# A change to a kernel

A Trainium2 kernel in raw Bass. Each change is traced through the code before it is run; then its result is given, and at the end why.

## The inputs

From the reference program:

~~~python
D_MODEL = 1024
BATCH = 1
SEQ = 256
DEPTH = 2
DEC_BATCH = 1
DEC_SEQ = 32
PAST_LEN = 256
CHUNK = 64
Q_BLOCK = 128
N_A_LAYERS = DEPTH // 2
N_B_LAYERS = DEPTH - N_A_LAYERS
MLA_HEADS = 12
QK_NOPE_DIM = 64
QK_ROPE_DIM = 32
V_HEAD_DIM = 64
Q_LORA = 384
KV_LORA = 256
ROPE_BASE = 10000.0
DIFF_HEADS = 6
DIFF_DIM = 64
MEM_LEN = 256
MEM_HEADS = 4
MEM_DIM = 64
MEM_WIDTH = MEM_HEADS * MEM_DIM
MAIN_WIDTH = MLA_HEADS * V_HEAD_DIM
MIX_WIDTH = MAIN_WIDTH + MEM_WIDTH
A_IN = Q_LORA + KV_LORA + QK_ROPE_DIM + MEM_WIDTH
B_Q = DIFF_HEADS * 2 * DIFF_DIM
B_IN = B_Q + MEM_WIDTH
B_V = DIFF_HEADS * 2 * DIFF_DIM
NUM_BUCKETS = 32
MAX_DISTANCE = 128
N_EXPERTS = 16
N_GROUPS = 4
EXPERTS_PER_GROUP = N_EXPERTS // N_GROUPS
TOP_K = 2
D_EXPERT = 512
DN_ALPHA = (2 * DEPTH) ** 0.25
DN_BETA = (8 * DEPTH) ** -0.25
EPS = 1e-6
kernel_name = 'yoco_mla_diffattn_grouped_moe_stream_step'
~~~

The reference program's inputs, by name, type and shape:

~~~text
x_prompt: float32 [1, 256, 1024]
x_sample: float32 [1, 32, 1024]
cache_mla_ckv: float32 [1, 1, 256, 256]
cache_mla_kpe: float32 [1, 1, 256, 32]
cache_diff_k: float32 [1, 256, 6, 2, 64]
cache_diff_v: float32 [1, 256, 6, 128]
cache_mem_k: float32 [2, 1, 256, 4, 64]
cache_mem_v: float32 [2, 1, 256, 4, 64]
mem_prompt: float32 [1, 256, 1024]
w_in_a: float32 [1, 1024, 928]
q_norm_g: float32 [1, 384]
kv_norm_g: float32 [1, 256]
w_uq: float32 [1, 384, 1152]
w_ukv: float32 [1, 256, 1536]
w_in_b: float32 [1, 1024, 1024]
w_kv_shared: float32 [1024, 1536]
lambda_q1: float32 [1, 64]
lambda_k1: float32 [1, 64]
lambda_q2: float32 [1, 64]
lambda_k2: float32 [1, 64]
diff_norm_g: float32 [1, 128]
rel_bias: float32 [32, 6]
w_mem_kv: float32 [2, 1024, 512]
w_out: float32 [2, 1024, 1024]
ln1_g: float32 [2, 1024]
ln1_b: float32 [2, 1024]
ln2_g: float32 [2, 1024]
ln2_b: float32 [2, 1024]
router_w: float32 [1024, 16]
router_bias: float32 [16]
expert_w_gate: float32 [2, 16, 1024, 512]
expert_w_up: float32 [2, 16, 1024, 512]
expert_w_down: float32 [2, 16, 512, 1024]
~~~

## The kernel

This version passes the check below. Parts that the changes do not touch are left out, as marked.

~~~python
import math
from contextlib import ExitStack
import numpy as np
import concourse.bass as bass
from concourse import mybir
F32 = mybir.dt.float32
I32 = mybir.dt.int32
U32 = mybir.dt.uint32
ALU = mybir.AluOpType
ACT = mybir.ActivationFunctionType
AX = mybir.AxisListType
D = 1024
SEQ, DEC, PAST, MEM = 256, 32, 256, 256
NT = SEQ + DEC
NK = SEQ + PAST + DEC
DEPTH = 2
CHUNK = 64
P = 128
KC = D // P
AH, NOPE, ROPE, VD = 12, 64, 32, 64
QKD = NOPE + ROPE
QL, KVL = 384, 256
BH, BD = 6, 64
BQ = BH * 2 * BD
MH, MD = 4, 64
MW = MH * MD
MAIN = AH * VD
A_IN = QL + KVL + ROPE + MW
NE, NG, EPG, FE = 16, 4, 4, 512
CAP = 64
PASSES = -(-NT // CAP)
PACK = 2 * NT
XGW = PACK + CAP
ROWS = NE * CAP
ALPHA = (2 * DEPTH) ** 0.25
EPS = 1e-6
MASKED = -1e30
LAM_INIT = 0.8 - 0.6 * math.exp(-0.3 * 1)
TOKS = [(0, P), (P, P), (2 * P, DEC)]
KEYS = [(0, P), (P, P), (2 * P, P), (3 * P, P), (4 * P, DEC)]
SAMPLE_KEY = SEQ
NSK = PAST + DEC
BIAS_D0 = SEQ + DEC - 1
BIAS_W = BIAS_D0 + P
BIAS_ROWS = P + 2
CONST = {}
_at = 0
for _name, _n in (("ident", P), ("ones", P), ("tri", P), ("cosq", NT), ("sinq", NT), ("rot", ROPE),
                  ("cost", 3 * 16), ("sint", 3 * 16), ("iota", PACK), ("rowbase", NE), ("tri4", EPG * EPG)):
    CONST[_name] = (_at, _n)
    _at += _n
CONST_W = _at
def shape_constants():
    c = np.zeros((P, CONST_W), np.float32)
    def put(name, rows, value):
        a, n = CONST[name]
        c[rows, a:a + n] = value
# ... lines 58 to 71 left out
    put("rot", slice(NOPE, QKD), rot)
    ct, st = np.zeros((3, P, half), np.float32), np.zeros((3, P, half), np.float32)
    for t, (a, n) in enumerate(TOKS):
        ct[t, :n], st[t, :n] = cos[a:a + n], sin[a:a + n]
    put("cost", slice(None), ct.transpose(1, 0, 2).reshape(P, -1))
    put("sint", slice(None), st.transpose(1, 0, 2).reshape(P, -1))
    put("iota", slice(None), np.arange(PACK))
    put("rowbase", slice(None), np.arange(NE) * CAP)
    put("tri4", slice(None), np.tril(np.ones((EPG, EPG)), -1).reshape(-1))
    d = np.arange(BIAS_W) - BIAS_D0
    n = np.abs(d)
    large = 8 + sum((n >= edge).astype(int) for edge in (12, 16, 23, 32, 46, 64, 91))
    bucket = np.where(d > 0, 16, 0) + np.where(n < 8, n, large)
    return c, (bucket[None, :] == np.arange(32)[:, None]).astype(np.float32)
def encoder_step(nc, ins, outs):
    ctx = ExitStack()
    with ctx:
        def sem(name):
            return ctx.enter_context(nc.semaphore(name))
        ARENA = 52900
        arena = ctx.enter_context(nc.sbuf_tensor("arena", [P, ARENA], F32))
        class Region:
            def __init__(self, start, end=ARENA):
                self.at, self.end = start, end
            def cut(self, *dims):
                n = int(np.prod(dims))
                v = arena[:, self.at:self.at + n]
                self.at += n
                assert self.at <= self.end, (self.at, self.end)
                if len(dims) == 2:
                    v = v.rearrange("p (a b) -> p a b", a=dims[0])
                elif len(dims) == 3:
                    v = v.rearrange("p (a b c) -> p a b c", a=dims[0], b=dims[1])
                return v
        SLOT = 4096
        base = Region(0)
        ring = [base.cut(SLOT) for _ in range(6)]
        x_tok = base.cut(3, D)
# ... lines 110 to 127 left out
        flag = ctx.enter_context(nc.sbuf_tensor("flag", [1, 1], I32))
        starts = ctx.enter_context(nc.sbuf_tensor("starts", [1, PASSES * NE], I32))
        out_row = ctx.enter_context(nc.sbuf_tensor("out_row", [P, 2 * 3], U32))
        def cst(name, rows=slice(0, P)):
            a, n = CONST[name]
            return const[rows, a:a + n]
        ident, ones, tri = cst("ident"), cst("ones"), cst("tri")
        Z = base.at
# ... lines 136 to 177 left out
        mem_raw1 = prob1_t[:, :, :].rearrange("p a b -> p (a b)").rearrange("p (s t w) -> p s t w", s=2, t=2)
        sq_tmp = Region(zk).cut(3, MAIN)
        head_ss = Region(zk + 3 * MAIN).cut(3, BH)
        zt = Region(ckv_at, ckv_at + 2 * NK)
        rel_tab, onehot, bias_row = zt.cut(BH), zt.cut(BIAS_W), zt.cut(BIAS_W)
        zm = Region(Z + 3 * D + 2 * D)
        xg_all = zm.cut(KC, XGW)
        pick = zm.cut(3, PACK)
        back = Region(Z + 5 * D).cut(2, 3, D)
        zm.at = max(zm.at, Z + 5 * D + 6 * D)
        xg = zm.cut(2, KC, CAP)
        hid = zm.cut(2, 256)
        hid_t = zm.cut(2, 2, P)
        y_out = zm.cut(2, 512)
        zr = Region(Z)
        act = zr.cut(2, 256)
# ... lines 194 to 217 left out
        bank = [ctx.enter_context(nc.psum_tensor(f"bank{i}", [P, 512], F32)) for i in range(8)]
        bias_dram = nc.dram_tensor("bias_rows", (BH, BIAS_ROWS, BIAS_W), F32, kind="Internal").ap()
        y_dram = nc.dram_tensor("expert_rows", (PASSES * ROWS, D), F32, kind="Internal").ap()
# ... lines 221 to 230 left out
        proj_ready = sem("proj_ready")
# ... lines 232 to 239 left out
        o_ready = sem("o_ready"); o_copied = sem("o_copied")
        lam_sum = sem("lam_sum"); lam_exp = sem("lam_exp")
        ss_ready = sem("ss_ready"); ss_root = sem("ss_root"); mix_ready = sem("mix_ready")
        var_ready = sem("var_ready"); var_root = sem("var_root"); ln_done = sem("ln_done")
        r_expd = sem("r_expd"); sel_ready = sem("sel_ready")
        pick_ready = sem("pick_ready"); starts_ready = sem("starts_ready")
        xg_ready = [sem(f"xg_ready{j}") for j in range(2)]
        gu_ready = [sem(f"gu_ready{j}") for j in range(2)]
        sig_ready = [sem(f"sig_ready{j}") for j in range(2)]
        h_ready = [sem(f"h_ready{j}") for j in range(2)]
        ht_ready = [sem(f"ht_ready{j}") for j in range(2)]
        ht_copied = [sem(f"ht_copied{j}") for j in range(2)]
        y_ready = [sem(f"y_ready{j}") for j in range(2)]
        y_copied = [sem(f"y_copied{j}") for j in range(2)]
        y_stored = [sem(f"y_stored{j}") for j in range(2)]
        dve_moe = sem("dve_moe")
        back_in = [sem(f"back_in{t}") for t in range(3)]
        OV = ("ov_w", "ov_xg", "ov_gu", "ov_sig", "ov_h", "ov_ht", "ov_htc", "ov_y", "ov_yc", "ov_st", "ov_dve")
        ov = [{n: sem(f"{n}_{l}") for n in OV} for l in range(DEPTH)]
        out_mem = sem("out_mem"); out_kv = sem("out_kv"); out_dk = sem("out_dk"); out_y = sem("out_y")
        RING0, RING = 5, 3
        stages = [
            ("bias", "v"), ("memx", "av" * 2), ("memkv", "av" * 2), ("x0", "vavav"), ("memt0", "av"),
            ("ckv", "aaa"), ("cq", "aaa"), ("qm", "av"), ("cqss", "a"), ("ckvt", "vav"), ("kpet", "vv"),
            ("v0", "av" * 5),
            ("kq0", "av" * 4 + "av" * 4), ("kq1", "av" * 4 + "av" * 4), ("kq2", "av" * 4 + "av" * 4),
            ("mixt0", "avava"), ("out0", "v" * 6), ("x1", "avava"), ("logit0", "a"), ("rank0", "v"), ("pack0", "av" * 8),
            ("x2", "avava"),
            ("kvs", "av" * 4 + "a"), ("qd", "av" * 4), ("kt1", "vavavav"), ("memt1", "av"),
            ("mixt1", "avava"), ("out1", "v" * 6), ("x3", "avava"), ("logit1", "a"), ("rank1", "v"), ("pack1", "av" * 8),
        ]
        job0, order = {}, ""
        for name, who in stages:
            job0[name] = len(order)
            order += who
        def emptied(n):
            return evac[order[n]], order[:n + 1].count(order[n])
        def ring_bank(n):
            return bank[RING0 + n % RING]
        def mine(name, who):
            a = job0[name]
            s = dict(stages)[name]
            return [(k, a + k) for k in range(len(s)) if s[k] == who]
        def job_end(name):
            return job0[name] + len(dict(stages)[name])
        steps = [[("mp", h) for h in range(MH)] + [("ms", 0)]
# ... lines 286 to 288 left out
        SEGS = {"mp": [(0, 256), (256, 512)], "ap": [(0, 128), (128, 384)], "dp": [(0, 128), (128, 384)]}
        BLOCKS = {"mp": [(0, 0, 0), (0, 1, 128), (1, 0, 256), (1, 1, 384)],
                  "ap": [(0, 0, 0), (1, 0, 128), (1, 1, 256)], "dp": [(0, 0, 0), (1, 0, 128), (1, 1, 256)]}
        NS = [len(s) for s in steps]
        def s_bank(n, m=0):
            return bank[((0, 1, 4), (5, 6, 7))[m][n % 3]]
        T_LAG, O_LAG = 2, 3
# ... lines 296 to 305 left out
        def wait_if(eng, s, value):
            if not isinstance(value, int) or value > 0:
                eng.wait_ge(s, value)
        class Own:
            def __init__(self, eng, own):
                self.eng, self.own, self.n, self.last = eng, own, {}, None
            def __call__(self, ins, s=None):
                s = self.own if s is None else s
                self.n[s.name] = self.n.get(s.name, 0) + 1
                ins.then_inc(s, 1)
                self.last = (s, self.n[s.name])
            def settle(self):
                self.eng.wait_ge(*self.last)
# ... lines 319 to 341 left out
            def half_loads(name, src, after):
                sp.wait_ge(proj_ready, job_end(after))
                v = src.rearrange("(p k) f -> p k f", k=KC)
                for i in range(2):
                    sp.dma_start(w_out[i], v[:, 4 * i:4 * i + 4, :]).then_inc(w_in[name], 16)
            def load_up(l, e, j, s):
                for u, name in enumerate(("expert_w_gate", "expert_w_up")):
                    src = ins[name][l][bass.ds(e, 1)].rearrange("o (p k) f -> (o p) k f", k=KC)
                    sp.dma_start(gu[j][:, u], src).then_inc(s, 16)
            def load_down(l, e, j, s):
                src = ins["expert_w_down"][l].rearrange("e (h p c) n -> e p h c n", h=2, c=2)
                for h in range(2):
                    sp.dma_start(dn[j][:, h], src[bass.ds(e, 1), :, h].rearrange("o p c n -> (o p) c n")).then_inc(s, 16)
            def experts(l, before_up0, before_down, before_up1):
                sp.wait_ge(proj_ready, job_end(before_up0))
                load_up(l, 0, 0, gu_in[0])
                sp.wait_ge(proj_ready, job_end(before_down))
                load_down(l, 0, 0, dn_in[0])
                load_down(l, 1, 1, dn_in[1])
                sp.wait_ge(proj_ready, job_end(before_up1))
                load_up(l, 1, 1, gu_in[1])
                with sp.Fori(1, NE // 2) as i:
                    for j in range(2):
                        sp.wait_ge(gu_ready[j], i + 8 * l)
                        load_up(l, 2 * i + j, j, gu_in[j])
                        sp.wait_ge(y_ready[j], i + 8 * l)
                        load_down(l, 2 * i + j, j, dn_in[j])
                sp.wait_ge(starts_ready, l + 1)
                more = sp.value_load(flag[0:1, 0:1], min_val=0, max_val=1)
                sp.wait_ge(y_ready[0], 8 * (l + 1))
                with sp.If(more > 0):
                    load_up(l, 0, 0, ov[l]["ov_w"])
                    load_down(l, 0, 0, ov[l]["ov_w"])
                    with sp.Fori(1, NE) as e:
                        sp.wait_ge(ov[l]["ov_y"], (PASSES - 1) * e)
                        load_up(l, e, 0, ov[l]["ov_w"])
                        load_down(l, e, 0, ov[l]["ov_w"])
                    sp.wait_ge(ov[l]["ov_y"], (PASSES - 1) * NE)
# ... lines 380 to 398 left out
            def skewed(first_query, heads, rows, cols):
                a = BIAS_D0 - first_query
                v = flat[heads, a:a + P * (BIAS_W - 1)].rearrange("h (q w) -> q h w", w=BIAS_W - 1)
                return v[0:rows, :, 0:cols]
# ... lines 403 to 421 left out
        def _(pe):
            mm, tr = nc.tensor.matmul, nc.tensor.transpose
            job = [0]
            def fill(name=None):
                n = job[0]
                if name:
                    assert job0[name] == n, (name, n, job0[name])
                if n >= RING:
                    pe.wait_ge(*emptied(n - RING))
                job[0] += 1
                return ring_bank(n)
            def to_features(name, src, ready, before):
                for t, (a, n) in enumerate(TOKS):
                    if ready is not None:
                        pe.wait_ge(ready, before + t + 1)
                    per = 4 if t < 2 else 8
                    for k0 in range(0, KC, per):
                        b = fill(name if t == 0 and k0 == 0 else None)
                        for k in range(per):
                            last = tr(b[:, k * n:(k + 1) * n], src[0:n, t, k0 + k::KC], ident[0:n, 0:n])
                        last.then_inc(proj_ready, 1)
# ... lines 443 to 550 left out
            def keys_queries(g):
# ... lines 552 to 561 left out
                for hh in range(4):
# ... lines 563 to 567 left out
                    last.then_inc(proj_ready, 1)
                    pe.wait_ge(*emptied(job[0] - 1))
                    b = fill()
                    mm(b[NOPE:QKD, 0:NT], cst("rot", slice(NOPE, QKD)), q_feat[NOPE:QKD, hh, :], start=True, stop=True,
                       tile_position=(64, 64)).then_inc(proj_ready, 1)
            def project_out(l):
                pe.wait_ge(w_in[f"out{l}"], 32)
                for t, (a, n) in enumerate(TOKS):
                    for c in range(2):
                        b = fill(f"out{l}" if (t, c) == (0, 0) else None)
                        if (t, c) == (0, 0):
                            pe.wait_ge(*emptied(job0[f"out{l}"] - 1))
                            pe.wait_ge(*emptied(job0[f"out{l}"] - 2))
                        for k in range(KC):
                            last = mm(b[0:n, :], x_feat[:, k, a:a + n], w_out[k // 4][:, k % 4, 512 * c:512 * (c + 1)],
                                      start=k == 0, stop=k == KC - 1)
                        last.then_inc(proj_ready, 1)
            def route(l):
                b = fill(f"logit{l}")
                pe.wait_ge(*emptied(job0[f"logit{l}"] - 1))
                pe.wait_ge(*emptied(job0[f"logit{l}"] - 2))
                for t, (a, n) in enumerate(TOKS):
                    for k in range(KC):
                        last = mm(b[0:n, NE * t:NE * (t + 1)], x_feat[:, k, a:a + n], router_w[:, k, :],
                                  start=k == 0, stop=k == KC - 1)
                last.then_inc(proj_ready, 1)
                b = fill(f"rank{l}")
                pe.wait_ge(sel_ready, l + 1)
                for t, (a, n) in enumerate(TOKS):
                    for u in range(t):
                        mm(b[0:n, NE * t:NE * (t + 1)], ones[:, 0:n], sel_any[:, NE * u:NE * (u + 1)],
                           start=u == 0, stop=False)
                    mm(b[0:n, NE * t:NE * (t + 1)], tri[0:n, 0:n], sel_any[0:n, NE * t:NE * (t + 1)],
                       start=t == 0, stop=True)
                for t, (a, n) in enumerate(TOKS):
                    last = mm(b[:, 3 * NE:4 * NE], ones[0:n, :], sel_any[0:n, NE * t:NE * (t + 1)],
                              start=t == 0, stop=t == 2)
                last.then_inc(proj_ready, 1)
                pe.wait_ge(pick_ready, l + 1)
                for k in range(KC):
                    for c in range(2):
                        b = fill(f"pack{l}" if (k, c) == (0, 0) else None)
                        for t, (a, n) in enumerate(TOKS):
                            last = mm(b[:, 0:NT], x_tok[0:n, t, k::KC], pick[0:n, t, NT * c:NT * (c + 1)],
                                      start=t == 0, stop=t == 2)
                        last.then_inc(proj_ready, 1)
            def expert_up(j):
                for k in range(KC):
                    for half in range(2):
                        last = mm(bank[j][64 * half:64 * half + 64, :].rearrange("p (u f) -> p u f", u=2),
                                  xg[:, j, k, :], gu[j][:, :, k, 256 * half:256 * half + 256],
                                  start=k == 0, stop=k == KC - 1, tile_position=(0, 64 * half))
                return last
            def expert_turn(j):
                for c in range(2):
                    last = tr(bank[2][:, P * c:P * c + P], hid[:, j, c::2], ident)
                return last
            def expert_down(j):
                for half in range(2):
                    for c in range(2):
                        for n in range(2):
                            last = mm(bank[3 + j][64 * n:64 * n + 64, :], hid_t[:, j, c, 64 * half:64 * half + 64],
                                          dn[j][:, half, c, 512 * n:512 * n + 512],
                                      start=(half, c) == (0, 0), stop=(half, c) == (1, 1), tile_position=(0, 64 * n))
                return last
            def experts(l):
                def up(i, j):
                    pe.wait_ge(gu_in[j], 32 * i + 256 * l + 32)
                    pe.wait_ge(xg_ready[j], i + 8 * l + 1)
                    expert_up(j).then_inc(gu_ready[j], 1)
                def down(i, j):
                    at = i + 8 * l
                    pe.wait_ge(h_ready[j], at + 1)
                    expert_turn(j).then_inc(ht_ready[j], 1)
                    pe.wait_ge(ht_copied[j], at + 1)
                    pe.wait_ge(dn_in[j], 32 * i + 256 * l + 32)
                    wait_if(pe, y_copied[j], at)
                    expert_down(j).then_inc(y_ready[j], 1)
                def pair(i, last=False):
                    up(i, 1)
                    down(i, 0)
                    if not last:
                        up(i + 1, 0)
                    down(i, 1)
                up(0, 0)
                pair(0)
                with pe.Fori(1, NE // 2 - 1) as i:
                    pair(i)
                pair(NE // 2 - 1, last=True)
                pe.wait_ge(starts_ready, l + 1)
                more = pe.value_load(flag[0:1, 0:1], min_val=0, max_val=1)
                with pe.If(more > 0):
                    o = ov[l]
                    with pe.Fori(0, NE) as e:
                        with pe.Fori(0, PASSES - 1) as q:
                            n = (PASSES - 1) * e + q
                            pe.wait_ge(o["ov_w"], 64 * e + 64)
                            pe.wait_ge(o["ov_xg"], n + 1)
                            expert_up(0).then_inc(o["ov_gu"], 1)
                            pe.wait_ge(o["ov_h"], n + 1)
                            expert_turn(0).then_inc(o["ov_ht"], 1)
                            pe.wait_ge(o["ov_htc"], n + 1)
                            expert_down(0).then_inc(o["ov_y"], 1)
            pe.wait_ge(const_in, 16)
            pe.wait_ge(bias_in, 32)
# ... lines 673 to 681 left out
            for l in range(2):
                pe.wait_ge(w_in[f"mem{l}"], 16)
                for t in range(2):
                    b = fill("memkv" if (l, t) == (0, 0) else None)
                    if (l, t) == (0, 0):
                        pe.wait_ge(*emptied(job0["memkv"] - 1))
                        pe.wait_ge(*emptied(job0["memkv"] - 2))
                    for k in range(KC):
                        last = mm(b[:, :], mem_feat_in[:, k, P * t:P * t + P], w_mem[l][:, k, :],
# ... lines 691 to 693 left out
            to_features("x0", x_tok, None, 0)
            pe.wait_ge(*emptied(job0["memkv"] + 1))
            pe.wait_ge(*emptied(job0["memkv"]))
            pe.wait_ge(smem_in, 32)
            for s, src in enumerate((mem_k0[:, 0], smem_k0)):
# ... lines 699 to 703 left out
            pe.wait_ge(w_in["ina"], 32)
            pe.wait_ge(*emptied(job0["x0"] + 4))
            pe.wait_ge(*emptied(job0["x0"] + 3))
            for t, (a, n) in enumerate(TOKS):
                b = fill("ckv" if t == 0 else None)
# ... lines 709 to 809 left out
        def _(ac):
            own = Own(ac, act_own)
            f = nc.scalar.activation
            def jobs(name):
                for k, n in mine(name, "a"):
                    ac.wait_ge(proj_ready, n + 1)
                    yield k, ring_bank(n)
            def out_of(ins):
                own(ins, evac["a"])
# ... lines 819 to 832 left out
            def copies(name, dst):
                for k, b in jobs(name):
                    d, s = dst(k, b)
                    out_of(nc.scalar.copy(d, s))
            def feat_dst(k, b):
                if k == 4:
                    return (x_feat[:, :, SEQ:NT], b[:, 0:KC * DEC].rearrange("p (k n) -> p k n", n=DEC))
                t, k0 = k // 2, 4 * (k % 2)
                return x_feat[:, k0:k0 + 4, P * t:P * t + P], b[:, :].rearrange("p (k n) -> p k n", n=P)
# ... lines 842 to 867 left out
            def attention(l):
                s0 = sum(NS[:l])
                def exps(n):
                    kind, h = steps[l][n]
                    b = s_bank(n)
                    ac.wait_ge(stats_ready, s0 + n + 1)
                    p = prob[:, n % 2, :] if l == 0 else prob1[:, n % 2].rearrange("p a b -> p (a b)")
                    if s0 + n >= 2:
                        ac.wait_ge(pt_ready, s0 + n - 1)
                    if kind in ("mp", "ap"):
                        for i, (a, z) in enumerate(SEGS[kind]):
                            last = f(p[:, a:z], b[:, a:z], ACT.Exp, bias=neg_max[:, n % 3, i:i + 1],
                                     accum_out=row_sum[:, n % 3, i:i + 1])
                            if i == 0:
                                own(last)
                    elif kind == "dp":
                        for m in range(2):
                            for i, (a, z) in enumerate(SEGS[kind]):
                                c = 2 * i + m
                                last = f(prob1[:, n % 2, m, a:z], prob1[:, n % 2, m, a:z], ACT.Exp,
                                         bias=neg_max[:, n % 3, c:c + 1], accum_out=row_sum[:, n % 3, c:c + 1])
                                if (m, i) != (1, 1):
                                    own(last)
                    else:
                        nk = MEM if kind == "ms" else NSK
                        src = p[:, 0:nk] if kind == "ds" else b[:, 0:nk]
                        last = f(p[:, 0:nk], src, ACT.Exp, bias=neg_max[:, n % 3, 0:1],
                                 accum_out=row_sum[:, n % 3, 0:1])
                    own(last, exp_done)
                def turned(n):
                    kind, h = steps[l][n]
                    ac.wait_ge(pt_ready, s0 + n + 1)
                    pt = (prob_t if l == 0 else prob1_t)[:, n % 2, :]
                    w = {"mp": 512, "ap": 384, "dp": 384}.get(kind, 2 * P)
                    last = nc.scalar.copy(pt[:, 0:w], bank[2][:, 0:w])
                    if kind in ("as", "ds"):
                        own(last)
                        last = nc.scalar.copy(pt[0:DEC, 2 * P:3 * P], bank[2][0:DEC, 2 * P:3 * P])
                    own(last, pt_copied)
                for n in range(NS[l] + T_LAG):
                    if l == 0 and n < NS[0] and n >= 5 and (n - 5) % 5 == 0:
                        keys_queries((n - 5) // 5)
                    if n < NS[l]:
                        exps(n)
                    if n >= T_LAG:
                        turned(n - T_LAG)
            def keys_queries(g):
                for k, b in jobs(f"kq{g}"):
                    hh = k // 2 % 4
                    if k < 8:
                        out_of(nc.scalar.copy(k_feat[0:NOPE, g % 2, hh, 0:NK // 2], b[0:NOPE, 0:NK // 2]))
                    else:
                        out_of(nc.scalar.mul(q_feat[0:QKD, hh, :], b[0:QKD, 0:NT], QKD ** -0.5))
            def roots(n):
                ac.wait_ge(var_ready, n + 1)
                own(f(rstd, mean_var[:, :, 1:2], ACT.Sqrt, bias=eps_col, scale=1.0), var_root)
            def act_expert(j):
                return f(act[:, j, :], bank[j][:, 0:256], ACT.Exp, scale=-1.0)
            def experts(l):
                def gate(i, j):
                    ac.wait_ge(gu_ready[j], i + 8 * l + 1)
                    act_expert(j).then_inc(sig_ready[j], 1)
                def store(i, j):
                    at = i + 8 * l
                    wait_if(ac, y_stored[j], 32 * i + 256 * l)
                    ac.wait_ge(y_ready[j], at + 1)
                    nc.scalar.copy(y_out[:, j, :], bank[3 + j][:, :]).then_inc(y_copied[j], 1)
                    ac.wait_ge(y_copied[j], at + 1)
                    for n in range(2):
                        ac.dma_start(y_dram[bass.ds(2 * CAP * i + CAP * j, CAP), 512 * n:512 * n + 512],
                                     y_out[64 * n:64 * n + 64, j, :]).then_inc(y_stored[j], 16)
                def pair(i, last=False):
                    gate(i, 1)
                    store(i, 0)
                    if not last:
                        gate(i + 1, 0)
                    store(i, 1)
                gate(0, 0)
                pair(0)
                with ac.Fori(1, NE // 2 - 1) as i:
                    pair(i)
                pair(NE // 2 - 1, last=True)
                ac.wait_ge(starts_ready, l + 1)
                more = ac.value_load(flag[0:1, 0:1], min_val=0, max_val=1)
                with ac.If(more > 0):
                    o = ov[l]
                    for j in range(2):
                        ac.wait_ge(y_stored[j], 256 * (l + 1))
                    with ac.Fori(0, NE) as e:
                        with ac.Fori(0, PASSES - 1) as q:
                            n = (PASSES - 1) * e + q
                            ac.wait_ge(o["ov_gu"], n + 1)
                            act_expert(0).then_inc(o["ov_sig"], 1)
                            ac.wait_ge(o["ov_y"], n + 1)
                            nc.scalar.copy(y_out[:, 0, :], bank[3][:, :]).then_inc(o["ov_yc"], 1)
                            ac.wait_ge(o["ov_yc"], n + 1)
                            for c in range(2):
                                ac.dma_start(y_dram[bass.ds(CAP * e + ROWS * q + ROWS, CAP), 512 * c:512 * c + 512],
                                             y_out[64 * c:64 * c + 64, 0, :]).then_inc(o["ov_st"], 16)
                            ac.wait_ge(o["ov_st"], 32 * n + 32)
            def after_attention(l):
                copies(f"mixt{l}", feat_dst)
                roots(2 * l)
                copies(f"x{2 * l + 1}", feat_dst)
                ac.wait_ge(r_cleared, l + 1)
                for k, b in jobs(f"logit{l}"):
                    own(f(r_exp[:, 0:2 * NE], b[:, 0:2 * NE], ACT.Exp, scale=-1.0))
                    out_of(f(r_exp[0:DEC, 2 * NE:3 * NE], b[0:DEC, 2 * NE:3 * NE], ACT.Exp, scale=-1.0))
                copies(f"pack{l}", lambda k, b: (xg_all[:, k // 2, NT * (k % 2):NT * (k % 2) + NT], b[:, 0:NT]))
                experts(l)
                roots(2 * l + 1)
            attention(0)
            after_attention(0)
            copies("x2", feat_dst)
            def kvs_dst(k, b):
                t, c = k // 3, k % 3
                n = TOKS[t][1]
                kt = (0, 1, 4)[t]
                return {0: [(k_new[0:n, t, 0:512], b[0:n, :])],
                        1: [(k_new[0:n, t, 512:BQ], b[0:n, 0:256]), (v_all[0:n, kt, 0:256], b[0:n, 256:512])],
                        2: [(v_all[0:n, kt, 256:BQ], b[0:n, :])]}[c]
# ... lines 989 to 1005 left out
        def _(ve):
            own = Own(ve, dve_own)
            V = nc.vector
            tt, ts, stt, red = V.tensor_tensor, V.tensor_scalar, V.scalar_tensor_tensor, V.tensor_reduce
            def step(ins, s=None):
                own(ins, s)
                own.settle()
            def jobs(name):
                for k, n in mine(name, "v"):
                    ve.wait_ge(proj_ready, n + 1)
                    yield k, ring_bank(n)
            def out_of(ins):
                own(ins, evac["v"])
            def copies(name, dst):
                for k, b in jobs(name):
                    d, s = dst(k, b)
                    out_of(V.tensor_copy(d, s))
            def feat_dst(k, b):
                if k == 4:
                    return (x_feat[:, :, SEQ:NT], b[:, 0:KC * DEC].rearrange("p (k n) -> p k n", n=DEC))
                t, k0 = k // 2, 4 * (k % 2)
                return x_feat[:, k0:k0 + 4, P * t:P * t + P], b[:, :].rearrange("p (k n) -> p k n", n=P)
# ... lines 1028 to 1064 left out
            def ckvt_dst(k, b):
                if k < 2:
                    return ckv_feat[:, k, 0:512], b[:, :]
                return ckv_feat[:, :, 512:NK], b[:, 0:2 * DEC].rearrange("p (c n) -> p c n", c=2)
# ... lines 1069 to 1083 left out
            def keys_queries(g):
                for k, b in jobs(f"kq{g}"):
                    hh = k // 2 % 4
                    if k < 8:
                        out_of(V.tensor_copy(k_feat[0:NOPE, g % 2, hh, NK // 2:NK], b[0:NOPE, 0:NK // 2]))
                    else:
                        r = slice(NOPE, QKD)
                        own(tt(rope_tmp[r, :], b[r, 0:NT], cst("sinq", r), ALU.mult), evac["v"])
                        step(tt(q_feat[r, hh, :], q_feat[r, hh, :], cst("cosq", r), ALU.mult))
                        step(tt(q_feat[r, hh, :], q_feat[r, hh, :], rope_tmp[r, :], ALU.add), q_ready)
# ... lines 1094 to 1175 left out
            def layernorm(n, signal):
                for t in range(3):
                    for c in range(2):
                        own(V.bn_stats(bn[:, t, 6 * c:6 * c + 6], x_tok[:, t, 512 * c:512 * c + 512]))
                    own.settle()
                    own(V.bn_aggr(mean_var[:, t, :], bn[:, t, :]), var_ready if t == 2 else None)
                ve.wait_ge(var_root, n + 1)
                step(V.reciprocal(rstd, rstd))
                ve.wait_ge(ln_in, 32 * (n + 1))
                for t in range(3):
                    x = x_tok[:, t, :]
                    step(ts(x, x, mean_var[:, t, 0:1], rstd[:, t, :], ALU.subtract, ALU.mult))
                    step(tt(x, x, ln_par[:, 0, :], ALU.mult))
                    step(tt(x, x, ln_par[:, 1, :], ALU.add), signal)
# ... lines 1190 to 1196 left out
                def ranks(src, n, g, e, out):
                    v = src.rearrange("p (g e) -> p g e", e=4)
                    other, self_ = (v.unsqueeze(2).broadcast_to([P, n, 4, 4]), v.unsqueeze(3).broadcast_to([P, n, 4, 4]))
                    g4, e4 = (z.rearrange("p (g i j) -> p g i j", i=4, j=4) for z in (g, e))
                    own(tt(g4, other, self_, ALU.is_gt))
                    step(tt(e4, other, self_, ALU.is_equal))
                    t4 = cst("tri4").unsqueeze(1).broadcast_to([P, n, 16])
                    step(tt(e.rearrange("p (g k) -> p g k", k=16), e.rearrange("p (g k) -> p g k", k=16), t4, ALU.mult))
                    step(tt(g, g, e, ALU.add))
                    step(red(out.rearrange("p (g i) -> p g i", i=4), g4, AX.X, ALU.add))
# ... lines 1207 to 1216 left out
                def chosen(src, s, out):
                    step(tt(picked, src, sel[:, s, :], ALU.mult))
                    step(red(out, picked.rearrange("p (t e) -> p t e", e=NE), AX.X, ALU.add))
# ... lines 1220 to 1253 left out
            def hidden(j, s, n, signal):
                ts(act[:, j, :], act[:, j, :], 1.0, None, ALU.add).then_inc(s, 1)
                ve.wait_ge(s, n + 1)
                V.reciprocal(act[:, j, :], act[:, j, :]).then_inc(s, 1)
                ve.wait_ge(s, n + 2)
                tt(act[:, j, :], act[:, j, :], bank[j][:, 0:256], ALU.mult).then_inc(s, 1)
                ve.wait_ge(s, n + 3)
                tt(hid[:, j, :], act[:, j, :], bank[j][:, 256:512], ALU.mult).then_inc(signal, 1)
            def hidden_t(j, signal):
                V.tensor_copy(hid_t[:, j].rearrange("p c n -> p (c n)"), bank[2][:, 0:256]).then_inc(signal, 1)
            def experts(l):
                def form(i, j):
                    ve.wait_ge(sig_ready[j], i + 8 * l + 1)
                    hidden(j, dve_moe, 6 * i + 3 * j + 48 * l, h_ready[j])
                def turned(i, j):
                    ve.wait_ge(ht_ready[j], i + 8 * l + 1)
                    hidden_t(j, ht_copied[j])
                def pair(i, last=False):
                    turned(i, 0)
                    form(i, 1)
                    turned(i, 1)
                    if not last:
                        form(i + 1, 0)
                form(0, 0)
                pair(0)
                with ve.Fori(1, NE // 2 - 1) as i:
                    pair(i)
                pair(NE // 2 - 1, last=True)
                ve.wait_ge(starts_ready, l + 1)
                more = ve.value_load(flag[0:1, 0:1], min_val=0, max_val=1)
                with ve.If(more > 0):
                    o = ov[l]
                    with ve.Fori(0, NE) as e:
                        with ve.Fori(0, PASSES - 1) as q:
                            n = (PASSES - 1) * e + q
                            ve.wait_ge(o["ov_sig"], n + 1)
                            hidden(0, o["ov_dve"], 3 * (PASSES - 1) * e + 3 * q, o["ov_h"])
                            ve.wait_ge(o["ov_ht"], n + 1)
                            hidden_t(0, o["ov_htc"])
            def after_attention(l):
# ... lines 1294 to 1298 left out
                    out_of(stt(x, x, ALPHA, b[0:n, :], ALU.mult, ALU.add))
                own(V.memset(counts, 0.0))
                step(V.memset(r_exp, 0.0), r_cleared)
                layernorm(2 * l, ln_done)
                copies(f"x{2 * l + 1}", feat_dst)
                route(l)
                for k, b in jobs(f"pack{l}"):
                    out_of(V.tensor_copy(xg_all[:, k // 2, NT * (k % 2):NT * (k % 2) + NT], b[:, 0:NT]))
                for t in range(3):
                    own(ts(x_tok[:, t, :], x_tok[:, t, :], ALPHA, None, ALU.mult))
                experts(l)
                for t, (a, n) in enumerate(TOKS):
                    ve.wait_ge(back_in[t], 32 * (l + 1))
                    for s in range(2):
                        step(stt(x_tok[0:n, t, :], back[0:n, s, t, :], gates[0:n, s, t:t + 1], x_tok[0:n, t, :],
                                 ALU.mult, ALU.add))
                layernorm(2 * l + 1, ln_done)
# ... lines 1316 to 1359 left out
        def _(po):
            own = Own(po, pool_own)
            G = nc.gpsimd
# ... lines 1363 to 1365 left out
            for c, w, name in ((0, KVL, "ckv"), (KVL, ROPE, "kpe")):
                po.dma_start(ckv_past[:, :, c:c + w],
                             ins["cache_mla_" + name][0, 0].rearrange("(t p) f -> p t f", p=P)).then_inc(cache_in, 16)
            po.wait_ge(*emptied(job0["bias"]))
            po.dma_start(bias_dram, bias_row[0:BH, :].unsqueeze(1).broadcast_to([BH, BIAS_ROWS, BIAS_W])).then_inc(bias_out, 16)
            po.wait_ge(*emptied(job0["kpet"] + 1))
            for g in range(2):
                for hh in range(4):
# ... lines 1374 to 1376 left out
            def ln_load(g, b, l):
                for i, name in enumerate((g, b)):
                    po.dma_start(ln_par[:, i, :], ins[name][l].partition_broadcast(P)).then_inc(ln_in, 16)
            def layer(l):
                po.wait_ge(o_ready, sum(NS[:l + 1]))
                if l == 1:
                    po.wait_ge(out_dk, 64)
                ln_load("ln1_g", "ln1_b", l)
                po.wait_ge(ln_done, 6 * l + 3)
                ln_load("ln2_g", "ln2_b", l)
                own(G.memset(xg_all[:, :, PACK:XGW], 0.0))
                own.settle()
                for n in range(job_end(f"pack{l}") - 2, job_end(f"pack{l}")):
                    po.wait_ge(*emptied(n))
                po.wait_ge(starts_ready, l + 1)
                more = po.value_load(flag[0:1, 0:1], min_val=0, max_val=1)
                def pair(i):
                    for j in range(2):
                        wait_if(po, gu_ready[j], i + 8 * l)
                        at = po.value_load(starts[0:1, bass.ds(2 * i + j, 1)], min_val=0, max_val=PACK)
                        G.tensor_copy(xg[:, j], xg_all[:, :, bass.ds(at, CAP)]).then_inc(xg_ready[j], 1)
                pair(0)
                with po.Fori(1, NE // 2) as i:
                    pair(i)
                for j in range(2):
                    po.wait_ge(y_stored[j], 256 * (l + 1))
                def bring_back(rows):
                    for t, (a, n) in enumerate(TOKS):
                        for s in range(2):
                            c = 3 * s + t
                            po.indirect_dma_start(back[0:n, s, t, :], None, y_dram[0:rows, :],
                                                  bass.IndirectOffsetOnAxis(out_row[0:n, c:c + 1], axis=0)).then_inc(back_in[t], 16)
                with po.If(more < 1):
                    bring_back(ROWS)
                with po.If(more > 0):
                    o = ov[l]
                    with po.Fori(0, NE) as e:
                        with po.Fori(0, PASSES - 1) as q:
                            n = (PASSES - 1) * e + q
                            at = po.value_load(starts[0:1, bass.ds(NE * q + NE + e, 1)], min_val=0, max_val=PACK)
                            G.tensor_copy(xg[:, 0], xg_all[:, :, bass.ds(at, CAP)]).then_inc(o["ov_xg"], 1)
                            po.wait_ge(o["ov_st"], 32 * n + 32)
                    bring_back(PASSES * ROWS)
            layer(0)
            layer(1)
_INS = ["x_prompt", "x_sample", "cache_mla_ckv", "cache_mla_kpe", "cache_diff_k", "cache_diff_v", "cache_mem_k",
        "cache_mem_v", "mem_prompt", "w_in_a", "q_norm_g", "kv_norm_g", "w_uq", "w_ukv", "w_in_b", "w_kv_shared",
        "lambda_q1", "lambda_k1", "lambda_q2", "lambda_k2", "diff_norm_g", "rel_bias", "w_mem_kv", "w_out", "ln1_g",
        "ln1_b", "ln2_g", "ln2_b", "router_w", "router_bias", "expert_w_gate", "expert_w_up", "expert_w_down"]
_OUTS = [("y_prompt", (1, SEQ, D)), ("y_sample", (1, DEC, D)),
# ... lines 1427 to 1431 left out
def kernel(**inputs):
# ... lines 1433 to 1437 left out
    arrays.update(constants=constants, bucket_onehot=onehot)
    arrays = {f"in_{name}": a for name, a in arrays.items()}
    ins = {name[3:]: nc.dram_tensor(name, a.shape, mybir.dt.from_np(a.dtype), kind="ExternalInput").ap()
           for name, a in arrays.items()}
    outs = {name: nc.dram_tensor(f"out_{name}", shape, F32, kind="ExternalOutput").ap() for name, shape in _OUTS}
# ... lines 1443 to 1446 left out
~~~

## The check

Each version is built for the chip and then run in the instruction-level simulator with its race detector on. The run must end, and the outputs must be finite and agree with the reference within bounds. A version can fail by a data race, a semaphore race, a deadlock, NaN or inf, wrong values, a read of memory that it has not written, or a refusal by the build. The simulator fills memory that was never written with NaN and refuses most reads of bytes that still belong to an earlier tile.

## Change 1, to the kernel above

~~~diff
--- before.py
+++ after.py
@@ -46,7 +46,7 @@
 CONST = {}
 _at = 0
 for _name, _n in (("ident", P), ("ones", P), ("tri", P), ("cosq", NT), ("sinq", NT), ("rot", ROPE),
-                  ("cost", 3 * 16), ("sint", 3 * 16), ("iota", PACK), ("rowbase", NE), ("tri4", EPG * EPG)):
+                  ("cost", 3 * 16), ("sint", 3 * 16), ("iota", XGW), ("rowbase", NE), ("tri4", EPG * EPG)):
     CONST[_name] = (_at, _n)
     _at += _n
 CONST_W = _at
@@ -75,7 +75,7 @@
         ct[t, :n], st[t, :n] = cos[a:a + n], sin[a:a + n]
     put("cost", slice(None), ct.transpose(1, 0, 2).reshape(P, -1))
     put("sint", slice(None), st.transpose(1, 0, 2).reshape(P, -1))
-    put("iota", slice(None), np.arange(PACK))
+    put("iota", slice(None), np.arange(XGW))
     put("rowbase", slice(None), np.arange(NE) * CAP)
     put("tri4", slice(None), np.tril(np.ones((EPG, EPG)), -1).reshape(-1))
     d = np.arange(BIAS_W) - BIAS_D0
@@ -181,10 +181,8 @@
         zt = Region(ckv_at, ckv_at + 2 * NK)
         rel_tab, onehot, bias_row = zt.cut(BH), zt.cut(BIAS_W), zt.cut(BIAS_W)
         zm = Region(Z + 3 * D + 2 * D)
-        xg_all = zm.cut(KC, XGW)
-        pick = zm.cut(3, PACK)
-        back = Region(Z + 5 * D).cut(2, 3, D)
-        zm.at = max(zm.at, Z + 5 * D + 6 * D)
+        back = zm.cut(2, 3, D)
+        pick = zm.cut(3, XGW)
         xg = zm.cut(2, KC, CAP)
         hid = zm.cut(2, 256)
         hid_t = zm.cut(2, 2, P)
@@ -243,6 +241,7 @@
         var_ready = sem("var_ready"); var_root = sem("var_root"); ln_done = sem("ln_done")
         r_expd = sem("r_expd"); sel_ready = sem("sel_ready")
         pick_ready = sem("pick_ready"); starts_ready = sem("starts_ready")
+        packed = [sem(f"packed{j}") for j in range(2)]
         xg_ready = [sem(f"xg_ready{j}") for j in range(2)]
         gu_ready = [sem(f"gu_ready{j}") for j in range(2)]
         sig_ready = [sem(f"sig_ready{j}") for j in range(2)]
@@ -254,7 +253,7 @@
         y_stored = [sem(f"y_stored{j}") for j in range(2)]
         dve_moe = sem("dve_moe")
         back_in = [sem(f"back_in{t}") for t in range(3)]
-        OV = ("ov_w", "ov_xg", "ov_gu", "ov_sig", "ov_h", "ov_ht", "ov_htc", "ov_y", "ov_yc", "ov_st", "ov_dve")
+        OV = ("ov_w", "ov_pk", "ov_xg", "ov_gu", "ov_sig", "ov_h", "ov_ht", "ov_htc", "ov_y", "ov_yc", "ov_st", "ov_dve")
         ov = [{n: sem(f"{n}_{l}") for n in OV} for l in range(DEPTH)]
         out_mem = sem("out_mem"); out_kv = sem("out_kv"); out_dk = sem("out_dk"); out_y = sem("out_y")
         RING0, RING = 5, 3
@@ -263,10 +262,10 @@
             ("ckv", "aaa"), ("cq", "aaa"), ("qm", "av"), ("cqss", "a"), ("ckvt", "vav"), ("kpet", "vv"),
             ("v0", "av" * 5),
             ("kq0", "av" * 4 + "av" * 4), ("kq1", "av" * 4 + "av" * 4), ("kq2", "av" * 4 + "av" * 4),
-            ("mixt0", "avava"), ("out0", "v" * 6), ("x1", "avava"), ("logit0", "a"), ("rank0", "v"), ("pack0", "av" * 8),
+            ("mixt0", "avava"), ("out0", "v" * 6), ("x1", "avava"), ("logit0", "a"), ("rank0", "v"),
             ("x2", "avava"),
             ("kvs", "av" * 4 + "a"), ("qd", "av" * 4), ("kt1", "vavavav"), ("memt1", "av"),
-            ("mixt1", "avava"), ("out1", "v" * 6), ("x3", "avava"), ("logit1", "a"), ("rank1", "v"), ("pack1", "av" * 8),
+            ("mixt1", "avava"), ("out1", "v" * 6), ("x3", "avava"), ("logit1", "a"), ("rank1", "v"),
         ]
         job0, order = {}, ""
         for name, who in stages:
@@ -603,14 +602,12 @@
                     last = mm(b[:, 3 * NE:4 * NE], ones[0:n, :], sel_any[0:n, NE * t:NE * (t + 1)],
                               start=t == 0, stop=t == 2)
                 last.then_inc(proj_ready, 1)
-                pe.wait_ge(pick_ready, l + 1)
+            def expert_pack(j, at):
                 for k in range(KC):
-                    for c in range(2):
-                        b = fill(f"pack{l}" if (k, c) == (0, 0) else None)
-                        for t, (a, n) in enumerate(TOKS):
-                            last = mm(b[:, 0:NT], x_tok[0:n, t, k::KC], pick[0:n, t, NT * c:NT * (c + 1)],
-                                      start=t == 0, stop=t == 2)
-                        last.then_inc(proj_ready, 1)
+                    for t, (a, n) in enumerate(TOKS):
+                        last = mm(bank[5 + j][:, CAP * k:CAP * (k + 1)], x_tok[0:n, t, k::KC],
+                                  pick[0:n, t, bass.ds(at, CAP)], start=t == 0, stop=t == 2)
+                return last
             def expert_up(j):
                 for k in range(KC):
                     for half in range(2):
@@ -631,6 +628,9 @@
                                       start=(half, c) == (0, 0), stop=(half, c) == (1, 1), tile_position=(0, 64 * n))
                 return last
             def experts(l):
+                def pack(i, j):
+                    at = pe.value_load(starts[0:1, bass.ds(2 * i + j, 1)], min_val=0, max_val=PACK)
+                    expert_pack(j, at).then_inc(packed[j], 1)
                 def up(i, j):
                     pe.wait_ge(gu_in[j], 32 * i + 256 * l + 32)
                     pe.wait_ge(xg_ready[j], i + 8 * l + 1)
@@ -645,22 +645,30 @@
                     expert_down(j).then_inc(y_ready[j], 1)
                 def pair(i, last=False):
                     up(i, 1)
+                    if not last:
+                        pack(i + 1, 0)
                     down(i, 0)
                     if not last:
                         up(i + 1, 0)
+                        pack(i + 1, 1)
                     down(i, 1)
+                pe.wait_ge(pick_ready, l + 1)
+                expert_pack(0, 0).then_inc(packed[0], 1)
                 up(0, 0)
+                pe.wait_ge(starts_ready, l + 1)
+                pack(0, 1)
                 pair(0)
                 with pe.Fori(1, NE // 2 - 1) as i:
                     pair(i)
                 pair(NE // 2 - 1, last=True)
-                pe.wait_ge(starts_ready, l + 1)
                 more = pe.value_load(flag[0:1, 0:1], min_val=0, max_val=1)
                 with pe.If(more > 0):
                     o = ov[l]
                     with pe.Fori(0, NE) as e:
                         with pe.Fori(0, PASSES - 1) as q:
                             n = (PASSES - 1) * e + q
+                            at = pe.value_load(starts[0:1, bass.ds(NE * q + NE + e, 1)], min_val=0, max_val=PACK)
+                            expert_pack(0, at).then_inc(o["ov_pk"], 1)
                             pe.wait_ge(o["ov_w"], 64 * e + 64)
                             pe.wait_ge(o["ov_xg"], n + 1)
                             expert_up(0).then_inc(o["ov_gu"], 1)
@@ -923,7 +931,12 @@
                 own(f(rstd, mean_var[:, :, 1:2], ACT.Sqrt, bias=eps_col, scale=1.0), var_root)
             def act_expert(j):
                 return f(act[:, j, :], bank[j][:, 0:256], ACT.Exp, scale=-1.0)
+            def fill_xg(j):
+                return nc.scalar.copy(xg[:, j].rearrange("p k n -> p (k n)"), bank[5 + j][:, :])
             def experts(l):
+                def take(i, j):
+                    ac.wait_ge(packed[j], i + 8 * l + 1)
+                    fill_xg(j).then_inc(xg_ready[j], 1)
                 def gate(i, j):
                     ac.wait_ge(gu_ready[j], i + 8 * l + 1)
                     act_expert(j).then_inc(sig_ready[j], 1)
@@ -938,11 +951,16 @@
                                      y_out[64 * n:64 * n + 64, j, :]).then_inc(y_stored[j], 16)
                 def pair(i, last=False):
                     gate(i, 1)
+                    if not last:
+                        take(i + 1, 0)
                     store(i, 0)
                     if not last:
                         gate(i + 1, 0)
+                        take(i + 1, 1)
                     store(i, 1)
+                take(0, 0)
                 gate(0, 0)
+                take(0, 1)
                 pair(0)
                 with ac.Fori(1, NE // 2 - 1) as i:
                     pair(i)
@@ -956,6 +974,8 @@
                     with ac.Fori(0, NE) as e:
                         with ac.Fori(0, PASSES - 1) as q:
                             n = (PASSES - 1) * e + q
+                            ac.wait_ge(o["ov_pk"], n + 1)
+                            fill_xg(0).then_inc(o["ov_xg"], 1)
                             ac.wait_ge(o["ov_gu"], n + 1)
                             act_expert(0).then_inc(o["ov_sig"], 1)
                             ac.wait_ge(o["ov_y"], n + 1)
@@ -973,7 +993,6 @@
                 for k, b in jobs(f"logit{l}"):
                     own(f(r_exp[:, 0:2 * NE], b[:, 0:2 * NE], ACT.Exp, scale=-1.0))
                     out_of(f(r_exp[0:DEC, 2 * NE:3 * NE], b[0:DEC, 2 * NE:3 * NE], ACT.Exp, scale=-1.0))
-                copies(f"pack{l}", lambda k, b: (xg_all[:, k // 2, NT * (k % 2):NT * (k % 2) + NT], b[:, 0:NT]))
                 experts(l)
                 roots(2 * l + 1)
             attention(0)
@@ -1302,11 +1321,10 @@
                 layernorm(2 * l, ln_done)
                 copies(f"x{2 * l + 1}", feat_dst)
                 route(l)
-                for k, b in jobs(f"pack{l}"):
-                    out_of(V.tensor_copy(xg_all[:, k // 2, NT * (k % 2):NT * (k % 2) + NT], b[:, 0:NT]))
+                experts(l)
                 for t in range(3):
                     own(ts(x_tok[:, t, :], x_tok[:, t, :], ALPHA, None, ALU.mult))
-                experts(l)
+                own.settle()
                 for t, (a, n) in enumerate(TOKS):
                     ve.wait_ge(back_in[t], 32 * (l + 1))
                     for s in range(2):
@@ -1384,20 +1402,8 @@
                 ln_load("ln1_g", "ln1_b", l)
                 po.wait_ge(ln_done, 6 * l + 3)
                 ln_load("ln2_g", "ln2_b", l)
-                own(G.memset(xg_all[:, :, PACK:XGW], 0.0))
-                own.settle()
-                for n in range(job_end(f"pack{l}") - 2, job_end(f"pack{l}")):
-                    po.wait_ge(*emptied(n))
                 po.wait_ge(starts_ready, l + 1)
                 more = po.value_load(flag[0:1, 0:1], min_val=0, max_val=1)
-                def pair(i):
-                    for j in range(2):
-                        wait_if(po, gu_ready[j], i + 8 * l)
-                        at = po.value_load(starts[0:1, bass.ds(2 * i + j, 1)], min_val=0, max_val=PACK)
-                        G.tensor_copy(xg[:, j], xg_all[:, :, bass.ds(at, CAP)]).then_inc(xg_ready[j], 1)
-                pair(0)
-                with po.Fori(1, NE // 2) as i:
-                    pair(i)
                 for j in range(2):
                     po.wait_ge(y_stored[j], 256 * (l + 1))
                 def bring_back(rows):
@@ -1409,13 +1415,7 @@
                 with po.If(more < 1):
                     bring_back(ROWS)
                 with po.If(more > 0):
-                    o = ov[l]
-                    with po.Fori(0, NE) as e:
-                        with po.Fori(0, PASSES - 1) as q:
-                            n = (PASSES - 1) * e + q
-                            at = po.value_load(starts[0:1, bass.ds(NE * q + NE + e, 1)], min_val=0, max_val=PACK)
-                            G.tensor_copy(xg[:, 0], xg_all[:, :, bass.ds(at, CAP)]).then_inc(o["ov_xg"], 1)
-                            po.wait_ge(o["ov_st"], 32 * n + 32)
+                    po.wait_ge(ov[l]["ov_st"], 32 * NE * (PASSES - 1))
                     bring_back(PASSES * ROWS)
             layer(0)
             layer(1)
~~~

### Trace

1. The diff, hunk by hunk.
 - `iota` grows from PACK = 2·288 = 576 to XGW = 640 columns, in the table and in its values.
 - `xg_all` goes. `back` is cut first from `zm`, then `pick` as (3, XGW); the explicit `zm.at` line goes.
 - Semaphores `packed[0..1]` and `ov_pk` are added; stages `pack0` and `pack1` go.
 - PE: `expert_pack` gathers into `bank[5 + j]` straight from `x_tok` and `pick`. `pack` is placed in `pair` and in the prologue, and `expert_pack` in the overflow loop. The `pick_ready` wait moves into `experts`, and the `starts_ready` wait moves earlier.
 - ACT: `fill_xg`/`take` copy bank 5+j to `xg[:, j]` and increment `xg_ready[j]` or `ov_xg`. The pack copies go.
 - DVE: the pack copies go. The ALPHA scaling of `x_tok` moves after `experts(l)`, with a `settle`.
 - Pool: the memset, the waits on emptied pack jobs, both gather loops and the per-trip `ov_st` waits go; one `ov_st` wait stays.

2. Layout. `back` takes 2·3·1024 = 6144 words from Z+5120 to Z+11264, its old address. `pick` takes 1920 words to Z+13184; `xg` 1024, `hid` 512, `hid_t` 512 and `y_out` 1024 end at Z+16256. Formerly the end was Z+5120+5120+1728+3072 = Z+15040. Growth is 1216 words, plus 64 of constants if `const` lies below Z. Z comes from cuts left out, so no total against 52900 can be formed. `back` no longer overlaps `pick`, so a late gather cannot damage it.

3. Is every column of `pick` written? The matmul reads `pick[0:n, t, bass.ds(at, CAP)]` with at ≤ 576, so columns end at 640 = XGW, in bounds. The DVE code that writes `pick` is left out. `iota` and `pick` were both PACK wide and are now both XGW wide, so a whole-row comparison fits. Slot numbers stay below 576, so the tail compares to zero, which replaces the memset of `xg_all`.

4. Operands of `expert_pack`. The stationary is `x_tok[0:n, t, k::KC]`, [n,128], and the moving is [n,64]; the output is 64 columns at 64k, and 8·64 = 512 fp32 fill one bank. The groups run one after another. A `start` clears the bank's written bits but not its data, and each earlier k has finished, so no sum is lost. Feature order p·8+k equals the old one. `fill_xg` copies PSUM to SBUF on ACT, which may read PSUM.

5. Are banks 5 and 6 free at the first pack? Counting jobs: up to `v0` 40, the three `kq` 88, `mixt0` 93, `out0` 99, `x1` 104. So `logit0` is 104 and `rank0` is 105; 105 % 3 = 0 puts `rank0` in bank 5. The first `expert_pack(0, 0)` writes bank 5 after `pick_ready` alone, with no `emptied(105)` wait. Does DVE still read the rank bank after signalling `pick_ready`? A slot in the packed order needs both the rank columns and the count totals of columns 48–63, so the values enter before `pick`. Whether `starts` reads the bank again later is in `route`, left out; no printed line shows such a read.

6. Layer 1: `x2` starts at 106, then 111, 120, 128, 135, 137, 142, 148; `logit1` is 153 (bank 5) and `rank1` 154 (bank 6). Bank 5 is needed for `sel_ready`, hence drained before the ranks. Bank 6 is written by `pack(0, 1)` after `starts_ready`. The remaining ring jobs were covered by `emptied(job0[f"logit{l}"] - 1)`, `- 2` and earlier fills.

7. Trips by hand, l = 0. PE packs bank 5 (`packed[0]`=1); ACT `take(0,0)` gives `xg_ready[0]`=1; `up(0,0)` runs; `pack(0,1)` gives `packed[1]`=1. ACT does `gate(0,0)`, then `take(0,1)`. In `pair(0)`, `up(0,1)` runs, `pack(1,0)` makes `packed[0]`=2, and `down(0,0)` follows. ACT does `gate(0,1)`, `take(1,0)`, `store(0,0)`, `gate(1,0)`, `take(1,1)`, `store(0,1)`. PE's `up(1,0)` needs `xg_ready[0]`≥2, from a take that precedes the store. `pack(1,1)` precedes `down(0,1)`. No cycle appears. Middle trip i = 3 needs `packed[0]`≥5 for `take(4,0)`, and `pack(4,0)` is the fifth. The last pair packs nothing; each `packed[j]` reaches 8, and layer 1 waits from 9.

8. Does a refill overwrite data in use? `pack(i+1, j)` follows `up(i, j)`, which waited on `xg_ready[j]` = i+1, so ACT has drained the bank. `take(i+1, 0)` follows `gate(i, 0)` and `take(i+1, 1)` follows `gate(i, 1)`; each gate waited on the `expert_up` that read the old `xg[:, j]`. Both directions are ordered.

9. Expert 0 uses constant offset 0 before `starts_ready`. In a packed order its first segment begins at 0. Every `value_load` of `starts` on PE comes after the `starts_ready` wait.

10. `x_tok` scaling. PE reads `x_tok` until its last pack. DVE's last `turned` waits on `ht_ready[1]`, produced after all packs; the TensorE page of the Trainium skill says matmuls complete in program order. In overflow, `ov_ht` does the same. The new `own.settle()` then orders the three scalings before the `stt`.

11. Removed Pool waits. `bring_back` needs `out_row`, `y_dram` and a free `back`. `y_stored` ≥ 256(l+1) depends on ACT, PE and DVE `h_ready`, later than DVE's route. For l = 1, the `out_dk` wait still gates `ln_load`, hence `ln_in`, hence the first layernorm and everything after.

12. Overflow: PASSES = 5, 64 trips. `ov_st` totals 32·64 = 2048, equal to `32 * NE * (PASSES - 1)`. ACT's next `fill_xg` follows its `ov_st` wait, so `ov_xg` still keeps PE's `expert_up` and `expert_down` behind the former y copy. ACT's wait on `y_stored` precedes its first `fill_xg`, guarding bank 3. `ov_pk` and `ov_xg` count n+1 on both sides.

13. Stale names: do remaining lines call a `pack` stage? The printed uses are all removed. The SP calls passing `before_up0` and its fellows are left out.

14. After the experts, `x2` fills banks 5–7 behind layernorm's `ln_done`, later than every pack and take.

15. Weighing: no printed line yields a fault. The riskiest access is the first write of bank 5, where `rank0` sat; `pe.wait_ge(pick_ready, l + 1)` closes it so far as the printed code tells. Space and the hidden `route` lines remain as lesser doubts. The forecast is a pass.

Verdict before the run: it passes the check (chance of passing: 75 in 100).

### Result

The version passed the check.

## Why change 1 passed

A near version failed with a data race:

~~~text
RaceCondition: Single-core race (core 0)
READ(arena) without proper synchronization with prior op WRITE(arena) which is DVE instruction #364, but this READ is only synchronized with DVE instructions through #363.
Prior Instruction I-4505 : DVE TensorScalarPtr out=[dt.float32@arena_set+24576:[[52900, 128], [1, 1024]]] in=[dt.float32@arena_set+24576:[[52900, 128], [1, 1024]], 1.4142135623730951] op0=AluOpType.mult reverse0=False op1=AluOpType.bypass reverse1=False apply_transpose=False is_tensor_scalar_addr=False is_scalar_tensor_tensor=False is_tensor_tensor_scan=False negate_second_output=False  update:S[dve_own]++1
[cut]
~~~

From that version to this one:

~~~diff
--- before.py
+++ after.py
@@ -1325,4 +1325,5 @@
                 for t in range(3):
                     own(ts(x_tok[:, t, :], x_tok[:, t, :], ALPHA, None, ALU.mult))
+                own.settle()
                 for t, (a, n) in enumerate(TOKS):
                     ve.wait_ge(back_in[t], 32 * (l + 1))
~~~

The change moves the `ALPHA` scaling of `x_tok` from before `experts(l)` to after it. The next DVE work is `stt(x_tok[0:n, t, :], ...)`, which reads what the scaling wrote.

The only other wait between them is `ve.wait_ge(back_in[t], 32 * (l + 1))`. Pool's gathers raise `back_in`, and they do not depend on the scaling. The added `own.settle()` waits for the third scaling's count on `dve_own`. VectorE is strict FIFO, so that covers all three.

The near version lacks only that line. Its message names a DVE multiply by 1.4142135623730951 at `arena_set+24576`. Six ring slots of 4096 words precede `x_tok`, so this is the scaling for t = 0, DVE instruction #364; the read was synchronized only through #363. The message is cut before naming the reader; it is likely the first `stt`.

In the earlier kernel `experts(l)` stood between the two. In it `hidden` waits on `dve_moe` counts raised by DVE instructions issued after the scaling.

The rule comes from the VectorE page and agrees with the message: the DRAIN between two DVE operations does not make a same-engine read after write safe; a semaphore wait does.

On a chip. No chip run of this version is shown, and a pass in the simulator leaves that open.

The trace in hindsight. The forecast was right. Step 10 decided it: "The new `own.settle()` then orders the three scalings before the `stt`."

Recounting gives the same layout end Z+16256, `rank0` at job 105 in bank 5, `rank1` at job 154 in bank 6, eight packs per `packed[j]`, and 2048 for `ov_st`.

Steps 3, 5, 6, 9, 11 and 13 rested partly on left-out lines: the writers of `pick`, `starts` and `out_row`, the last readers of the rank bank, and the callers on SP. The pass settles the space doubt and the stale-name doubt, and in the simulator the bank 5 and bank 6 doubts. Whether the run entered the overflow branch is not printed, so step 12 rests on the code alone.

To carry over. When a producer moves past a block that held the engine's own semaphore waits, check that a wait that covers that producer (on its own count or on that of a later instruction of the same engine) or an explicit drain still stands before the same engine reads its result; a wait on another engine's semaphore serves only if that engine signals after a wait that covers the producer.
